# A change to a kernel

A Trainium2 kernel in Tile. Each change is traced through the code before it is run; then its result is given, and at the end why.

## The inputs

From the reference program:

~~~python
D_MODEL = 1024
BATCH = 1
SEQ = 256
DEPTH = 2
HEAD_DIM = 64
N_HEADS = D_MODEL // HEAD_DIM
N_HEADS_A = N_HEADS // 2
N_KV_A = N_HEADS_A // 4
N_HEADS_B = N_HEADS - N_HEADS_A
D_FF = 4 * D_MODEL
GRID_W = 64
AXIAL_THETA = 10000.0
ROPE_THETA = 500000.0
ROPE_DIM = HEAD_DIM // 4
BLOCK_Q = 128
DILATED_PATTERNS = ((128, 1), (512, 4), (2048, 16))
NORM_EPS = 1e-6
NEG_INF = -1e30
QA_W = N_HEADS_A * HEAD_DIM
KVA_W = N_KV_A * HEAD_DIM
QB_W = N_HEADS_B * HEAD_DIM
IN_W = QA_W + 2 * KVA_W + 3 * QB_W
MIX_W = QA_W + QB_W
D_MIX = D_MODEL
A_HEADS = (3 * D_MIX) // (8 * HEAD_DIM)
A_WIDTH = A_HEADS * HEAD_DIM
IDX_HEADS = 4
IDX_DIM = HEAD_DIM
DSA_TOPK_MAX = 256
B_HEADS = D_MIX // (4 * HEAD_DIM)
B_QK_DIM = HEAD_DIM // 2
B_WIDTH = B_HEADS * HEAD_DIM
SUBLN_EPS = 1e-5
C_HEADS = A_HEADS
C_WIDTH = C_HEADS * HEAD_DIM
MOBA_BLOCK = 256
MOBA_TOPK = 3
ROPE_FRACTION = 4
MAX_POS_OFFSET = 1024
Q_BLOCK = 128
MOBA_Q_BLOCK = 32
D_FF_2 = 2816
N_EXPERTS = 8
TOP_K_EXPERTS = 2
def setup_inputs(seed=0):
    out = dict(first_inputs(seed))
    for name, value in second_inputs(seed + 1).items():
        if name != "x":
            out[name + "_2"] = value
    return out
def setup_inputs(seed=0):
    import zlib
    import numpy as np
    out = dict(_drawn_inputs(seed))
    spreads = {}
    factors = {'q_norm': 4.516,
     'k_norm': 4.526,
     'out_norm_a': 2.868,
     'out_norm_b': 3.338,
     'diff_lambda_2': 8.0,
     'diff_subln_2': 8.0,
     'b_ada_2': 2.916,
     'g_attn_2': 8.0,
     'g_ffn_2': 7.713,
     'g_final_2': 5.496}
    for name, (base, spread) in spreads.items():
        noise = np.random.default_rng([zlib.crc32(name.encode()), seed]).standard_normal(out[name].shape)
        drawn = base * np.exp(spread * noise) if base else spread * noise
        out[name] = __import__('jax').numpy.asarray(drawn.astype(out[name].dtype))
    for name, factor in factors.items():
        out[name] = (out[name] * factor).astype(out[name].dtype)
    return out
~~~

## The kernel

This version passes the check below. Parts that the changes do not touch are left out, as marked.

~~~python
import itertools
import math
from contextlib import ExitStack, contextmanager
import numpy as np
import concourse.bass as bass
import concourse.tile as tile
from concourse import mybir
from concourse._compat import with_exitstack
F32 = mybir.dt.float32
F32R = mybir.dt.float32r
BF16 = mybir.dt.bfloat16
I32 = mybir.dt.int32
AF = mybir.ActivationFunctionType
ALU = mybir.AluOpType
AX = mybir.AxisListType
PSUM = bass.MemoryType.PSUM
DRAM = bass.MemoryType.DRAM
S = 256
D = 1024
DEPTH = 2
# ... lines 21 to 27 stand in the diff
D_FF = 2816
N_EXP = 8
MORE = {"at": {"cut": 1}, "ml": {"raw": 1}, "ff": {"cut": 1}, "mo": {}}
FF_GROUPS = ((0, 768), (768, 768), (1536, 640), (2176, 640))
def _shape_constants():
    f = np.float32
    t = np.arange(S)
    parts = {}
# ... lines 36 to 42 stand in the diff
    def tables(pos, half, theta):
        freqs = np.float32(theta) ** (-np.arange(half, dtype=f) / f(half))
        ang = (pos.astype(f)[:, None] * freqs.astype(f)[None, :]).astype(f)
        return np.cos(ang).astype(f), np.sin(ang).astype(f)
    cr, sr = tables(t // 64, 16, 10000.0)
    cc, sc = tables(t % 64, 16, 10000.0)
    cp, sp = tables(t, 8, 500000.0)
    def rows(a):
        return a.reshape(2, 128, -1).transpose(1, 0, 2).reshape(128, -1)
    parts["rope_a_c"] = rows(np.concatenate([cr, cr, cc, cc], 1))
    parts["rope_a_s"] = rows(np.concatenate([-sr, sr, -sc, sc], 1))
    parts["rope_b_c"] = rows(np.concatenate([cp, cp], 1))
    parts["rope_b_s"] = rows(np.concatenate([-sp, sp], 1))
    d = np.abs(t[:, None] - t[None, :])
    m = (d <= 64).astype(f) + ((d % 4 == 0) & (d <= 256)) + ((d % 16 == 0) & (d <= 1024))
# ... lines 58 to 64 left out
    return np.ascontiguousarray(np.concatenate([v.astype(f) for v in parts.values()], 1)), offs
# ... lines 66 to 69 left out
def kernel_body(ctx: ExitStack, tc: tile.TileContext, I, out, stop=99):
    nc = tc.nc
    V, A, T, SY = nc.vector, nc.scalar, nc.tensor, nc.sync
    const = ctx.enter_context(tc.tile_pool(name="const", bufs=1))
# ... lines 74 to 76 left out
    acts = ctx.enter_context(tc.tile_pool(name="acts", bufs=2))
    small = ctx.enter_context(tc.tile_pool(name="small", bufs=4))
# ... lines 79 to 81 left out
    dram = ctx.enter_context(tc.tile_pool(name="dram", bufs=1, space=DRAM))
    def bank_a():
        return psA.tile([128, 512], F32, name="pa")
    def bank_t():
        return psT.tile([128, 512], F32, name="pt")
# ... lines 87 to 90 left out
    def bcast(ap, n):
        return bass.AP(tensor=ap.tensor, offset=ap.offset, ap=[[0, 128], [1, n]])
    x = state.tile([128, 2, D], F32, name="x")
    for tb in range(2):
# ... lines 95 to 98 left out
    def kcol(name):
        o, n = _KOFF[name]
        return kc[:, o - b0:o - b0 + n]
    ident = kcol("ident")
# ... lines 103 to 124 left out
    ones = const.tile([128, 128], F32, name="ones")
    V.memset(ones, 1.0)
    c_act = const.tile([128, 8], F32, name="c_act")
    A.activation(c_act, col("c_2", 0), AF.Silu)
    mod_d = dram.tile([DEPTH, 6 * D], F32, name="mod_d")
    rings = {"raw": [wraw] * 5, "cut": [wcut] * 3}
    names = itertools.count()
    turn_of = {"raw": 0, "cut": 0}
    def ring(kind):
        turn_of[kind] += 1
        return rings[kind][turn_of[kind] % len(rings[kind])]
    @contextmanager
    def longer(**more):
        with ExitStack() as c:
            for kind, n in more.items():
                spare = c.enter_context(tc.tile_pool(name=f"{kind}{next(names)}", bufs=n))
                rings[kind] += [spare] * n
# ... lines 142 to 147 stand in the diff
        return t
    def cut(raw):
        shape = [int(s) for s in raw.shape]
        pool = ring("cut")
# ... lines 152 to 158 stand in the diff
        for k in range(n):
            T.matmul(ps, a[k][0], b[0][:, k], start=start and k == 0, stop=False)
            T.matmul(ps, a[k][1], b[0][:, k], start=False, stop=False)
        for k in range(n):
            T.matmul(ps, a[k][0], b[1][:, k], start=False, stop=stop and k == n - 1)
    sums = [None]
    def note(tb, c):
# ... lines 166 to 176 stand in the diff
        v = small.tile(shape, F32, name="nv")
        w = small.tile(shape, F32, name="nw")
        y = small.tile(shape, F32, name="ny")
        V.tensor_scalar(v, src, 1.0 / n, eps, op0=ALU.mult, op1=ALU.add)
        V.tensor_scalar(w.bitcast(I32), v.bitcast(I32), 1, None, op0=ALU.logical_shift_right)
        V.tensor_scalar(y.bitcast(I32), w.bitcast(I32), -1.0, float(0x5F3759DF), op0=ALU.mult, op1=ALU.add)
        for i in range(3):
            V.scalar_tensor_tensor(w, y, -0.5, v, op0=ALU.mult, op1=ALU.mult)
            V.tensor_tensor(out=w, in0=w, in1=y, op=ALU.mult)
            V.scalar_tensor_tensor(dst if i == 2 else y, w, 1.5, y, op0=ALU.add, op1=ALU.mult)
    def split(hi, lo, src, g=None, b=None):
        if b is not None:
            full = small.tile([128, int(src.shape[-1])], F32, name="full", bufs=2)
            A.activation(hi, src, AF.Identity, scale=g, bias=b)
            V.tensor_scalar(full, src, g, b, op0=ALU.mult, op1=ALU.add)
            V.tensor_tensor(out=lo, in0=full, in1=hi.bitcast(F32), op=ALU.subtract)
        elif g is not None:
            A.activation(hi, src, AF.Copy, scale=g)
            V.scalar_tensor_tensor(lo, src, g, hi.bitcast(F32), op0=ALU.mult, op1=ALU.subtract)
        else:
            A.activation(hi, src, AF.Copy)
            V.tensor_tensor(out=lo, in0=src, in1=hi.bitcast(F32), op=ALU.subtract)
    def feature_major(src, g, b=None):
        h = acts.tile([128, 8, 2, S], F32R, name="hT")
        for kp in range(4):
            ps = bank_t().rearrange("p (j t) -> p j t", j=2)
            for j in range(2):
                for tb in range(2):
                    k = 2 * kp + j
                    T.transpose(ps[:, j, tb * 128:tb * 128 + 128], src[:, tb, k * 128:k * 128 + 128], ident)
            for j in range(2):
                k = 2 * kp + j
                split(h[:, k, 0], h[:, k, 1], ps[:, j], g[:, k:k + 1], None if b is None else b[:, k:k + 1])
        return h
    def project(w, groups, h, evac):
        for c0, chunks in groups:
# ... lines 213 to 215 left out
            for cw in chunks:
                ps = [bank_o() for _ in range(2)]
                for kh in range(2):
                    parts = cut(raws[kh][:, :, o:o + cw])
                    for tb in range(2):
                        s = slice(tb * 128, tb * 128 + 128)
                        mm3(ps[tb][:, :cw], [(h[:, kt, 0, s], h[:, kt, 1, s]) for kt in range(4 * kh, 4 * kh + 4)],
                            parts, start=kh == 0, stop=kh == 1)
# ... lines 224 to 226 left out
    def down_piece(w, k0, nk, kn, ps, h, hk0):
        raw = load(w, k0 * 128, nk, 0, D)
        cuts = [cut(raw[:, :, c * 512:c * 512 + 512]) for c in range(2)]
        for tb in range(2):
# ... lines 231 to 256 left out
    def copy_out(dst, src):
        flip[0] ^= 1
        if flip[0]:
            A.activation(dst, src, AF.Copy)
        else:
            V.tensor_copy(dst, src)
# ... lines 263 to 278 left out
        for tb in range(2):
# ... lines 280 to 286 left out
        ps = bank_a().rearrange("p (t k) -> p t k", t=2)
        for tb in range(2):
# ... lines 289 to 291 left out
    def soft(work, ps, mask, scale, causal, name="P"):
# ... lines 293 to 296 left out
        for tb in range(2):
# ... lines 298 to 308 left out
        for tb in range(2):
# ... lines 310 to 312 left out
        ps = bank_t()
        blocks = [(0, 0), (0, 1), (1, 1)] if causal else [(0, 0), (0, 1), (1, 0), (1, 1)]
        n = 128 * len(blocks)
        for i, (kb, tb) in enumerate(blocks):
# ... lines 317 to 324 left out
    def ada_steps(ada_pool, c_wide, layer):
        w = I["w_ada_2"][layer]
        for sec in range(3):
# ... lines 328 to 333 left out
            for kp in range(4):
                ps = bank_t()
                for k in range(2):
                    kt = 2 * kp + k
                    raw = ring("raw").tile([128, 2048], F32, name="raw")
# ... lines 339 to 352 left out
    def second(c2, k2):
# ... lines 354 to 365 left out
        for tb in range(2):
            V.tensor_scalar(ang[:, tb], invf, pos[:, tb:tb + 1], None, op0=ALU.mult)
        V.tensor_scalar(trn, ang, 1.0 / (2.0 * math.pi), 12582912.0, op0=ALU.mult, op1=ALU.add)
        V.tensor_scalar(trn, trn, 12582912.0, None, op0=ALU.subtract)
# ... lines 370 to 378 left out
        A.activation(ang, ang, AF.Sin, scale=0.5)
        A.activation(trn, trn, AF.Sin, scale=-0.5, bias=half_pi)
        V.tensor_tensor(out=trn, in0=trn, in1=ang, op=ALU.mult)
        V.tensor_tensor(out=ang, in0=ang, in1=ang, op=ALU.mult)
# ... lines 383 to 394 left out
        for l in range(DEPTH):
            for i in range(2):
                V.scalar_tensor_tensor(lj, lv[:, l, 2 * i], 1.0, lv[:, l, 2 * i + 1], op0=ALU.mult, op1=ALU.mult,
                                       accum_out=lam[:, l, i:i + 1])
        A.activation(lam, lam, AF.Exp)
        nlam = km.tile([128, DEPTH], F32, name="nlam")
        lam_init = [0.8 - 0.6 * math.exp(-0.3 * l) for l in range(DEPTH)]
        for l in range(DEPTH):
            V.scalar_tensor_tensor(nlam[:, l:l + 1], lam[:, l, 1:2], -lam_init[l], lam[:, l, 0:1],
                                   op0=ALU.add, op1=ALU.subtract)
        def modulation(l):
            rows = k2.tile([48, 128], F32, name="mrows")
            SY.dma_start(rows, mod_d[l].rearrange("(r p) -> r p", p=128))
            mc = k2.tile([128, 6, 8], F32, name="mcols")
            ps = bank_t()
            T.transpose(ps[:, :48], rows, ident[:48, :48])
            V.tensor_copy(mc, ps[:, :48].rearrange("p (a k) -> p a k", a=6))
# ... lines 412 to 419 stand in the diff
            xs = acts.tile([128, 2, D], F32, name="xs", tag="hT")
# ... lines 421 to 426 stand in the diff
                    s = slice(c * 512, c * 512 + 512)
                    t = pool.tile([128, 512], F32, name="gadd", tag="P")
                    V.tensor_tensor(out=t, in0=po[tb, c], in1=gate[:, s], op=ALU.mult)
                    V.tensor_tensor(out=x[:, tb, s], in0=x[:, tb, s], in1=t, op=ALU.add)
                    note(tb, c)
        def mixer(l, mc):
            hT = feature_major(scaled(rstd()), mc[:, 1], mc[:, 0])
            with tc.tile_pool(name=f"mx{l}", bufs=2) as work:
                yhl = acts.tile([128, 8, 2, S], F32R, name="hT")
                pj = work.tile([128, 2, D_IN_2], F32, name="pj", bufs=1)
                def evac(ps, tb, c0, n):
                    A.activation(pj[:, tb, c0:c0 + n], ps, AF.Copy)
# ... lines 439 to 466 left out
                sel = work.tile([128, 2, S], F32, name="sel", bufs=1)
                for tb in range(2):
                    n = 128 * (tb + 1)
                    for r_ in range(8):
                        m8 = small.tile([128, 8], F32, name="m8")
# ... lines 472 to 539 left out
        def dense(l, j, mc):
            hT = feature_major(scaled(rstd()), mc[:, 4], mc[:, 3])
            with longer(**MORE["ff"]), tc.tile_pool(name=f"ff{l}", bufs=2) as work:
                po = banks4()
                pend = None
                for c0, n in FF_GROUPS:
                    uT = work.tile([128, 6, 2, S], F32R, name="uT")
                    sg = work.tile([128, 6, S], F32, name="sg")
                    def evac_gate(f, ps, sg=sg):
                        t = halves(work, ps)
                        s = work.tile([128, S], F32, name="s1")
                        V.tensor_tensor(out=s, in0=ps[:, :S], in1=t, op=ALU.add)
                        A.activation(sg[:, f], s, AF.Silu)
                    def evac_up(f, ps, sg=sg, uT=uT):
                        t = halves(work, ps)
                        s = work.tile([128, S], F32, name="s1")
                        V.tensor_tensor(out=s, in0=ps[:, :S], in1=t, op=ALU.add)
                        V.tensor_tensor(out=s, in0=s, in1=sg[:, f], op=ALU.mult)
                        split(uT[:, f, 0], uT[:, f, 1], s)
                    up_group(I["w_ff_gate_2"][j], c0, n, hT, evac_gate)
                    up_group(I["w_ff_up_2"][j], c0, n, hT, evac_up)
                    if pend:
                        down_rows(I["w_ff_down_2"][j], *pend, 22, po)
# ... lines 563 to 646 stand in the diff
                            T.transpose(ps[:, i, tb * 128:tb * 128 + 128], oh[:, tb, i].bitcast(F32), ident)
# ... lines 648 to 685 stand in the diff
                    for kh in range(2):
                        for wi_, w in enumerate((wg, wu)):
                            raw = load(w[e], kh * 512, 4, c0, n)
                            if between[2 * kh + wi_]:
                                between[2 * kh + wi_]()
                            for c in range(2):
                                mm3(ps[wi_, c][:, :m],
                                    [(hg[:, kt, 0, ei], hg[:, kt, 1, ei]) for kt in range(4 * kh, 4 * kh + 4)],
                                    cut(raw[:, :, c * m:c * m + m]), start=kh == 0, stop=kh == 1)
                    a = work.tile([128, 768], F32, name="act")
                    for c in range(2):
                        s = slice(c * m, c * m + m)
                        A.activation(a[:, s], ps[0, c][:, :m], AF.Silu)
                        V.tensor_tensor(out=a[:, s], in0=a[:, s], in1=ps[1, c][:, :m], op=ALU.mult)
                    return a
                def turn(a, n, put):
                    for f0 in range(0, n // 128, 4):
                        m = min(4, n // 128 - f0)
                        ps = bank_t().rearrange("p (f s) -> p f s", f=4)
                        for f in range(m):
                            T.transpose(ps[:, f], a[:, (f0 + f) * 128:(f0 + f) * 128 + 128], ident)
                        put(f0, m, ps[:, :m])
                def turned_parts(a, n):
                    aT = work.tile([128, 2, 6, 128], F32R, name="aT")
                    turn(a, n, lambda f0, m, ps: split(aT[:, 0, f0:f0 + m], aT[:, 1, f0:f0 + m], ps))
                    return aT
                def down(e, c0, n, aT, pd):
                    for k0 in range(0, n // 128, 3):
                        nk = min(3, n // 128 - k0)
                        raw = load(wd[e], c0 + k0 * 128, nk, 0, D)
                        for c in range(2):
# ... lines 717 to 729 stand in the diff
                for e in range(N_EXP):
                    if e % 2 == 0:
                        hg, back = ready.pop()
                        steps = prepare((e + 2, e + 3), ready) if e + 2 < N_EXP else iter(())
                    for gi, (c0, n) in enumerate(FF_GROUPS):
# ... lines 735 to 741 stand in the diff
                        if todo:
                            down(*todo[:3], aT[0], pd)
                            if gi == 0:
                                finish(e - 1, todo[3], pd)
                        if gi == 0:
                            pd = [bank_a() for _ in range(2)]
                        todo = (e, c0, n, back[:, e % 2])
# ... lines 749 to 812 stand in the diff
        last = c2.enter_context(tc.tile_pool(name="last", bufs=1))
        fin = last.tile([128, D], F32, name="fin2")
        SY.dma_start(fin, bcast(I["g_final_2"], D))
        rs = rstd()
        for tb in range(2):
            V.scalar_tensor_tensor(x[:, tb], x[:, tb], rs[:, tb:tb + 1], fin, op0=ALU.mult, op1=ALU.mult)
    with ExitStack() as c1:
        k1 = c1.enter_context(tc.tile_pool(name="k1", bufs=1))
        ada = ada_all(k1)
        o0, o1 = _span("rope_a_c", "mult")
        kb = k1.tile([128, o1 - o0], F32, name="kb")
        SY.dma_start(kb, I["konst"][:, o0:o1])
        def k1col(name):
            o, n = _KOFF[name]
            return kb[:, o - o0:o - o0 + n].rearrange("p (t k) -> p t k", t=2)
        qkn = k1.tile([128, 2, DEPTH, 64], F32, name="qkn")
        SY.dma_start(qkn[:, 0].rearrange("p l d -> p (l d)"), bcast(I["q_norm"], DEPTH * 64))
        SY.dma_start(qkn[:, 1].rearrange("p l d -> p (l d)"), bcast(I["k_norm"], DEPTH * 64))
        mult = k1col("mult")
        for tb in range(2):
            for c in range(2):
                note(tb, c)
        for l in range(DEPTH):
            rs = rstd()
            hT = feature_major(x, col("norm1", l))
            yhl = acts.tile([128, 8, 2, S], F32R, name="hT")
            po = {}
            with longer(**MORE["at"]), tc.tile_pool(name=f"at{l}", bufs=2) as work:
                pa = work.tile([128, 2, 768], F32, name="pja", bufs=1)
                pb = work.tile([128, 2, 1536], F32, name="pjb", bufs=1)
                def evac(ps, tb, c0, n):
                    dst = pa[:, tb, c0:c0 + n] if c0 < 768 else pb[:, tb, c0 - 768:c0 - 768 + n]
# ... lines 845 to 930 left out
            with longer(**MORE["ml"]), tc.tile_pool(name=f"ml{l}", bufs=2) as work:
                rs = rstd()
                r2 = small.tile([128, 2], F32, name="r2")
                V.tensor_tensor(out=r2, in0=rs, in1=rs, op=ALU.mult)
                hT = feature_major(x, col("norm2", l))
# ... lines 936 to 952 left out
                for tb in range(2):
                    for c in range(2):
                        s = slice(c * 512, c * 512 + 512)
                        V.scalar_tensor_tensor(x[:, tb, s], po[tb, c], r2[:, tb:tb + 1], x[:, tb, s],
                                               op0=ALU.mult, op1=ALU.add)
                        note(tb, c)
            if stop == 2 * l + 1:
                break
        if stop >= 2 * DEPTH:
            fin = c1.enter_context(tc.tile_pool(name="kf", bufs=1)).tile([128, D], F32, name="fin")
            SY.dma_start(fin, bcast(I["final_norm"], D))
            rs = rstd()
            for tb in range(2):
                for c in range(2):
                    s = slice(c * 512, c * 512 + 512)
                    V.scalar_tensor_tensor(x[:, tb, s], x[:, tb, s], rs[:, tb:tb + 1], fin[:, s], op0=ALU.mult,
                                           op1=ALU.mult)
                    note(tb, c)
    if stop > 2 * DEPTH:
        with ExitStack() as c2:
            k2 = c2.enter_context(tc.tile_pool(name="k2", bufs=1))
            second(c2, k2)
    SY.dma_start(out[0].rearrange("(t p) d -> p t d", p=128), x)
_INS = ['x', 'norm1', 'w_in', 'q_norm', 'k_norm', 'out_norm_a', 'out_norm_b', 'w_out', 'norm2', 'w_mlp_in',
        'w_mlp_out', 'final_norm', 'c_2', 'positions_2', 'w_in_2', 'w_out_2', 'diff_lambda_2', 'diff_subln_2',
        'w_ada_2', 'b_ada_2', 'g_attn_2', 'g_ffn_2', 'w_ff_gate_2', 'w_ff_up_2', 'w_ff_down_2', 'w_router_2',
        'w_exp_gate_2', 'w_exp_up_2', 'w_exp_down_2', 'g_final_2']
_OUTS = [((1, S, D), 'float32')]
def kernel(**inputs):
    import numpy as _np
    import concourse.bacc as _bacc
    import concourse.tile as _tile
    from concourse import mybir as _mybir
    from concourse.bass_utils import run_bass_kernel_spmd as _run
    nc = _bacc.Bacc("TRN2", target_bir_lowering=False, num_devices=1)
    arrays, args = {}, {}
    for name in _INS + ["konst"]:
        a = _KONST if name == "konst" else _np.ascontiguousarray(inputs[name])
        arrays[f"in_{name}_dram"] = a
        args[name] = nc.dram_tensor(f"in_{name}_dram", a.shape, _mybir.dt.from_np(a.dtype), kind="ExternalInput").ap()
    shape, dtype = _OUTS[0]
# ... lines 994 to 998 left out
~~~

## The check

Each version is built for the chip and then run in the instruction-level simulator with its race detector on. The run must end, and the outputs must be finite and agree with the reference within bounds. A version can fail by a data race, a semaphore race, a deadlock, NaN or inf, wrong values, a read of memory that it has not written, or a refusal by the build. The simulator fills memory that was never written with NaN and refuses most reads of bytes that still belong to an earlier tile. Tile gives a tile its slot at its first write; tiles of one tag take their slots in the order in which the code first writes them, while other ready work may be reordered; a deadlock over slots is found when the kernel is built.

## Change 1, to the kernel above

~~~diff
--- before.py
+++ after.py
@@ -21,7 +21,6 @@
 EPS = 1e-6
 NEG = -8e30
 GONE = -3e38
-WHERE = 1
 D_IN = 2304
 D_HID = 4096
 D_IN_2 = 2756
@@ -36,7 +35,7 @@
     parts["ident"] = np.eye(128, dtype=f)
     parts["tri"] = (t[:128, None] < t[None, :128]).astype(f)
     parts["iota"] = np.broadcast_to(np.arange(128, dtype=f), (128, 128))
-    parts["rev8"] = np.broadcast_to(8.0 - np.arange(8, dtype=f), (128, 8))
+    parts["four"] = (t[:128, None] % 32 == t[None, :8]).astype(f)
     def inv2(rot):
         return (1.0 / (np.float32(500000.0) ** (np.arange(0, rot, 2, dtype=f) / f(rot)))).astype(f)
     parts["invf"] = np.broadcast_to(np.concatenate([inv2(16), inv2(8)]), (128, 12))
@@ -142,6 +141,9 @@
             yield
             for kind, n in more.items():
                 del rings[kind][-n:]
+    front = {}
+    def behind(engine):
+        return tc.issue_after(front[engine].ins) if front.get(engine) is not None else ExitStack()
     def load(w, r0, nk, c0, n):
         t = ring("raw").tile([128, nk, n], F32, name="raw")
         SY.dma_start(t, w[r0:r0 + 128 * nk, c0:c0 + n].rearrange("(k p) n -> p k n", p=128))
@@ -152,7 +154,8 @@
         hi = pool.tile(shape, F32R, name="whi")
         lo = pool.tile(shape, F32R, name="wlo")
         A.activation(hi, raw, AF.Copy)
-        V.tensor_tensor(out=lo, in0=raw, in1=hi.bitcast(F32), op=ALU.subtract)
+        with behind("dve"):
+            V.tensor_tensor(out=lo, in0=raw, in1=hi.bitcast(F32), op=ALU.subtract)
         return hi, lo
     def mm3(ps, a, b, start, stop):
         n = len(a)
@@ -166,11 +169,27 @@
         if tb + c == 0:
             sums[0] = small.tile([128, 2, 2], F32, name="sums")
         j0 = small.tile([128, 512], BF16, name="junk", bufs=2)
-        A.activation(j0, x[:, tb, c * 512:c * 512 + 512], AF.Square, accum_out=sums[0][:, tb, c:c + 1])
-    def rstd():
+        A.activation(j0, x[:, tb, c * 512:c * 512 + 512], AF.Square,
+                     accum_out=sums[0][:, tb, c:c + 1])
+    def newton(v, n, out):
+        y = small.tile([128, 2], F32, name="ny1", bufs=8)
+        m = small.tile([128, 1], F32, name="nm1", bufs=8)
+        V.tensor_scalar(y[:, 0:1].bitcast(I32), v.bitcast(I32), -0.5,
+                        float(0x5F3759DF) + (math.frexp(n)[1] - 1) * 2.0 ** 23, op0=ALU.mult, op1=ALU.add)
+        V.tensor_scalar(m, v, -0.5 / (n * n), None, op0=ALU.mult)
+        for i in range(3):
+            V.scalar_tensor_tensor(y[:, 1:2], y[:, 0:1], m, y[:, 0:1], op0=ALU.mult, op1=ALU.mult)
+            last = V.scalar_tensor_tensor(out if i == 2 else y[:, 0:1], y[:, 1:2], 1.5, y[:, 0:1], op0=ALU.add,
+                                          op1=ALU.mult)
+        return last
+    def rstd(first=False):
         rs = small.tile([128, 2], F32, name="rs")
-        V.tensor_tensor(out=rs, in0=sums[0][:, :, 0], in1=sums[0][:, :, 1], op=ALU.add)
-        to_rstd(rs, rs, D, EPS)
+        for tb in range(2):
+            v = small.tile([128, 1], F32, name="nv1", bufs=8)
+            V.tensor_scalar(v, sums[0][:, tb, 0:1], sums[0][:, tb, 1:2], D * EPS, op0=ALU.add, op1=ALU.add)
+            last = newton(v, 32.0, rs[:, tb:tb + 1])
+        if first:
+            front["dve"] = last
         return rs
     def to_rstd(dst, src, n, eps):
         shape = [int(d) for d in dst.shape]
@@ -412,8 +431,8 @@
             for i, g in ((1, "g_attn_2"), (4, "g_ffn_2")):
                 V.scalar_tensor_tensor(mc[:, i], mc[:, i], 1.0, col(g, l), op0=ALU.add, op1=ALU.mult)
             return mc
-        def gate_row(pool, l, i, tag):
-            t = pool.tile([128, D], F32, name="gate_row", tag=tag)
+        def gate_row(pool, l, i, tag, **kw):
+            t = pool.tile([128, D], F32, name="gate_row", tag=tag, **kw)
             SY.dma_start(t, bcast(mod_d[l, i * D:i * D + D], D))
             return t
         def scaled(rs):
@@ -421,6 +440,19 @@
             for tb in range(2):
                 V.tensor_scalar(xs[:, tb], x[:, tb], rs[:, tb:tb + 1], None, op0=ALU.mult)
             return xs
+        def router_weights(j, mc):
+            w32 = k2.tile([128, 8, 32], F32, name="w32")
+            V.memset(w32, 0.0)
+            wr = k2.tile([128, 8, N_EXP], F32, name="wr")
+            SY.dma_start(wr, I["w_router_2"][j].rearrange("(k p) e -> p k e", p=128))
+            wb = k2.tile([128, 8, N_EXP], F32, name="wb")
+            for dst, m in ((w32[:, :, :N_EXP], mc[:, 4]), (wb, mc[:, 3])):
+                V.tensor_tensor(out=dst, in0=wr, in1=m[:, :, None].to_broadcast([128, 8, N_EXP]), op=ALU.mult)
+            ps = bank_t()
+            T.matmul(ps[:, :64], ones, wb.rearrange("p k e -> p (k e)"), start=True, stop=True)
+            base = k2.tile([128, N_EXP], F32, name="base")
+            V.tensor_reduce(base, ps[:, :64].rearrange("p (k e) -> p e k", k=8), axis=AX.X, op=ALU.add)
+            return w32, base
         def gated_add(pool, po, gate):
             for tb in range(2):
                 for c in range(2):
@@ -563,84 +595,95 @@
                     pend = (uT, c0 // 128, n // 128)
                 down_rows(I["w_ff_down_2"][j], *pend, 22, po)
                 gated_add(work, po, gate_row(work, l, 5, tag="sg"))
-        def experts(l, j, mc):
+        def experts(l, j, mc, w32, base):
             wg, wu, wd = I["w_exp_gate_2"][j], I["w_exp_up_2"][j], I["w_exp_down_2"][j]
             G, B = mc[:, 4], mc[:, 3]
-            iota, rev8 = kcol("iota"), kcol("rev8")
             with longer(**MORE["mo"]), tc.tile_pool(name=f"mo{l}", bufs=2) as work:
-                xhl = work.tile([128, 2, 2, D], F32R, name="xhl", bufs=1)
-                xs = scaled(rstd())
-                hT = feature_major(xs, G, B)
-                for tb in range(2):
-                    split(xhl[:, 0, tb], xhl[:, 1, tb], xs[:, tb])
-                wr = work.tile([128, 8, N_EXP], F32, name="wr", bufs=1)
-                SY.dma_start(wr, I["w_router_2"][j].rearrange("(k p) e -> p k e", p=128))
-                whi, wlo = cut(wr)
-                ps = bank_t()
-                for kt in range(8):
-                    T.matmul(ps[:N_EXP], whi[:, kt], hT[:, kt].rearrange("p a t -> p (a t)"), start=kt == 0,
-                             stop=False)
-                    T.matmul(ps[:N_EXP, :S], wlo[:, kt], hT[:, kt, 0], start=False, stop=kt == 7)
-                lt = work.tile([N_EXP, 2, S], F32, name="lt", tag="act")
-                V.tensor_copy(lt[:, 0], ps[:N_EXP, S:])
-                V.tensor_tensor(out=lt[:, 1], in0=ps[:N_EXP, :S], in1=lt[:, 0], op=ALU.add)
-                ps = bank_t()
-                for tb in range(2):
-                    T.transpose(ps[:, tb * 8:tb * 8 + 8], lt[:, 1, tb * 128:tb * 128 + 128], ident[:8, :8])
-                lg = work.tile([128, 2, 8], F32, name="lg", bufs=1)
-                V.tensor_copy(lg, ps[:, :16].rearrange("p (t e) -> p t e", t=2))
-                top = work.tile([128, 2, 2], F32, name="top", bufs=1)
-                pick = work.tile([128, 2, 2, 8], F32, name="pick", bufs=1)
-                key = work.tile([128, 2, 8], F32, name="key", bufs=1)
-                kmax = work.tile([128, 2], F32, name="kmax", bufs=1)
-                def wide(t):
-                    return t[:, :, None].to_broadcast([128, 2, 8])
+                count = work.tile([128, 2, 128], F32, name="count", bufs=1)
                 for i in range(2):
-                    V.tensor_reduce(top[:, i], lg, axis=AX.X, op=ALU.max)
-                    V.tensor_tensor(out=key, in0=lg, in1=wide(top[:, i]), op=ALU.is_equal)
-                    V.tensor_tensor(out=key, in0=key, in1=rev8[:, None, :].to_broadcast([128, 2, 8]), op=ALU.mult)
-                    V.tensor_reduce(kmax, key, axis=AX.X, op=ALU.max)
-                    V.tensor_tensor(out=pick[:, i], in0=key, in1=wide(kmax), op=ALU.is_equal)
-                    if i == 0:
-                        V.scalar_tensor_tensor(lg, pick[:, i], GONE, lg, op0=ALU.mult, op1=ALU.add)
-                cw = work.tile([128, 2, 8], F32, name="cw", bufs=1)
-                w12 = work.tile([128, 2, 2], F32, name="w12", bufs=1)
-                V.tensor_tensor(out=w12[:, 1], in0=top[:, 1], in1=top[:, 0], op=ALU.subtract)
-                A.activation(w12[:, 1], w12[:, 1], AF.Exp)
-                V.tensor_scalar(w12[:, 0], w12[:, 1], 1.0, None, op0=ALU.add)
-                V.reciprocal(w12[:, 0], w12[:, 0])
-                V.tensor_tensor(out=w12[:, 1], in0=w12[:, 1], in1=w12[:, 0], op=ALU.mult)
-                for tb in range(2):
-                    V.tensor_scalar(cw[:, tb], pick[:, 0, tb], w12[:, 0, tb:tb + 1], None, op0=ALU.mult)
-                    V.scalar_tensor_tensor(cw[:, tb], pick[:, 1, tb], w12[:, 1, tb:tb + 1], cw[:, tb], op0=ALU.mult,
-                                           op1=ALU.add)
+                    V.tensor_scalar(count[:, i], kcol("iota"), 1000.0 + 128.0 * i, None, op0=ALU.add)
+                two = work.tile([128, 2, 8], F32, name="two", bufs=1)
+                V.memset(two, -GONE)
                 one_b = work.tile([128, 2, 128], BF16, name="one_b", bufs=1)
                 V.tensor_copy(one_b[:, 0], kcol("tri"))
                 V.memset(one_b[:, 1], 1.0)
+                rows = acts.tile([128, 3, D], F32, name="rows", tag="hT")
+                for i, v in enumerate((mod_d[l, 4 * D:5 * D], mod_d[l, 3 * D:4 * D], I["g_ffn_2"][l])):
+                    SY.dma_start(rows[:, i], bcast(v, D))
+                V.scalar_tensor_tensor(rows[:, 0], rows[:, 0], 1.0, rows[:, 2], op0=ALU.add, op1=ALU.mult)
+                gate = gate_row(work, l, 5, "gate", bufs=1)
+                xT = acts.tile([128, 8, S], F32, name="xT", tag="hT")
+                for kp in range(4):
+                    ps = bank_t().rearrange("p (j t) -> p j t", j=2)
+                    for i in range(2):
+                        for tb in range(2):
+                            k = 2 * kp + i
+                            T.transpose(ps[:, i, tb * 128:tb * 128 + 128], x[:, tb, k * 128:k * 128 + 128], ident)
+                    A.activation(xT[:, 2 * kp:2 * kp + 2], ps, AF.Copy)
+                rs = rstd(True)
+                ps = bank_t()
+                for kt in range(8):
+                    c = 32 * (kt % 4)
+                    T.matmul(ps[c:c + 32, :S], w32[:, kt], xT[:, kt], start=kt < 4, stop=kt >= 4, tile_position=(0, c))
+                lt = work.tile([128, S], F32, name="lt", tag="act")
+                A.activation(lt, ps[:, :S], AF.Copy)
+                ps = bank_t()
+                for tb in range(2):
+                    T.matmul(ps[:, tb * 8:tb * 8 + 8], lt[:, tb * 128:tb * 128 + 128], kcol("four"), start=True,
+                             stop=True)
+                lg = work.tile([128, 2, 8], F32, name="lg", bufs=1)
+                for tb in range(2):
+                    V.scalar_tensor_tensor(lg[:, tb], ps[:, tb * 8:tb * 8 + 8], rs[:, tb:tb + 1], base, op0=ALU.mult,
+                                           op1=ALU.add)
+                m8 = work.tile([128, 2, 8], F32, name="m8r", bufs=1)
+                left = work.tile([128, 2, 8], F32, name="left", bufs=1)
+                for tb in range(2):
+                    V.max(m8[:, tb], lg[:, tb])
+                V.tensor_copy(two[:, :, 0:2], m8[:, :, 0:2])
+                for tb in range(2):
+                    V.match_replace(left[:, tb], two[:, tb], lg[:, tb], GONE)
                 sel = work.tile([128, 2, 8], BF16, name="sel", bufs=1)
-                V.tensor_tensor(out=sel, in0=pick[:, 0], in1=pick[:, 1], op=ALU.add)
+                V.tensor_scalar(sel, left, GONE, None, op0=ALU.is_equal)
                 ps = bank_t()
                 T.matmul(ps[:, 0:8], one_b[:, 0], sel[:, 0], start=True, stop=True)
                 T.matmul(ps[:, 8:16], one_b[:, 1], sel[:, 0], start=True, stop=False)
                 T.matmul(ps[:, 8:16], one_b[:, 0], sel[:, 1], start=False, stop=True)
                 T.matmul(ps[:, 16:24], one_b[:, 1], sel[:, 0], start=True, stop=False)
                 T.matmul(ps[:, 16:24], one_b[:, 1], sel[:, 1], start=False, stop=True)
-                slot = work.tile([128, 2, 2, 8], F32, name="slot", bufs=1)
-                V.scalar_tensor_tensor(slot[:, 0], ps[:, 0:16].rearrange("p (t e) -> p t e", t=2), 1000.0, sel,
+                slot = work.tile([128, 2, 8], F32, name="slot", bufs=1)
+                V.scalar_tensor_tensor(slot, ps[:, 0:16].rearrange("p (t e) -> p t e", t=2), 1000.0, sel,
                                        op0=ALU.add, op1=ALU.mult)
-                V.tensor_scalar(slot[:, 1], slot[:, 0], -1128.0, None, op0=ALU.add)
-                V.tensor_scalar(slot[:, 0], slot[:, 0], -1000.0, None, op0=ALU.add)
                 most = work.tile([128, 1], F32, name="most", bufs=1)
                 V.tensor_reduce(most, ps[:, 16:24], axis=AX.X, op=ALU.max)
                 most_i = work.tile([128, 1], I32, name="most_i", bufs=1)
                 V.tensor_copy(most_i, most)
-                acc = work.tile([128, 2, D], F32, name="acc", bufs=1)
+                V.tensor_scalar(m8[:, :, 2], m8[:, :, 0], -1.0, None, op0=ALU.mult)
+                cw = work.tile([128, 2, 8], F32, name="cw", bufs=1)
+                den = work.tile([128, 2], F32, name="den", bufs=1)
+                for tb in range(2):
+                    A.activation(left[:, tb], lg[:, tb], AF.Exp, bias=m8[:, tb, 2:3])
+                    V.scalar_tensor_tensor(cw[:, tb], left[:, tb], 1.0, sel[:, tb], op0=ALU.mult, op1=ALU.mult,
+                                           accum_out=den[:, tb:tb + 1])
+                V.reciprocal(den, den)
+                for tb in range(2):
+                    V.tensor_scalar(cw[:, tb], cw[:, tb], den[:, tb:tb + 1], None, op0=ALU.mult)
+                xhl = work.tile([128, 2, 2, D], F32R, name="xhl", bufs=1)
+                for c in range(2):
+                    for tb in range(2):
+                        s = slice(c * 512, c * 512 + 512)
+                        hi, lo = xhl[:, 0, tb, s], xhl[:, 1, tb, s]
+                        h = lo.bitcast(F32)
+                        V.scalar_tensor_tensor(h, x[:, tb, s], rs[:, tb:tb + 1], rows[:, 0, s], op0=ALU.mult,
+                                               op1=ALU.mult)
+                        V.tensor_tensor(out=h, in0=h, in1=rows[:, 1, s], op=ALU.add)
+                        A.activation(hi, h, AF.Copy)
+                        V.tensor_tensor(out=lo, in0=h, in1=hi.bitcast(F32), op=ALU.subtract)
                 def route(es, base):
                     n = len(es)
                     oh = work.tile([128, 2, n, 128], F32R, name="oh", bufs=1)
                     for tb in range(2):
                         for i, e in enumerate(es):
-                            V.tensor_scalar(oh[:, tb, i], iota, slot[:, base, tb, e:e + 1], None, op0=ALU.is_equal)
+                            V.tensor_scalar(oh[:, tb, i], count[:, base], slot[:, tb, e:e + 1], None, op0=ALU.is_equal)
                     ps = bank_t().rearrange("p (e t) -> p e t", e=2)
                     for i in range(n):
                         for tb in range(2):
@@ -648,38 +691,34 @@
                     back = work.tile([128, n, S], F32R, name="back")
                     A.activation(back, ps[:, :n], AF.Copy)
                     return oh, back
-                def gather(oh, n, put):
-                    for kp in range(4):
-                        ps = bank_t().rearrange("p (j s) -> p j s", j=2)
-                        for i in range(2):
-                            kt = 2 * kp + i
-                            for q in range(4):
-                                T.matmul(ps[:, i, :n * 128], xhl[:, q % 2, q // 2, kt * 128:kt * 128 + 128],
-                                         oh[:, q // 2].rearrange("p e s -> p (e s)"), start=q == 0, stop=q == 3)
-                        for i in range(2):
-                            put(2 * kp + i, ps[:, i, :n * 128])
-                        yield
+                def gather(oh, ps, kt, parts):
+                    order = [(q, tb) for q in parts for tb in range(2)]
+                    for i, (q, tb) in enumerate(order):
+                        T.matmul(ps, xhl[:, q, tb, kt * 128:kt * 128 + 128], oh[:, tb].rearrange("p e s -> p (e s)"),
+                                 start=i == 0, stop=i == len(order) - 1)
                 def prepare(es, into):
                     oh, back = route(es, 0)
                     yield
                     hg = acts.tile([128, 8, 2, 2, 128], F32R, name="hT")
-                    def put(kt, ps):
-                        split(hg[:, kt, 0].rearrange("p e s -> p (e s)"), hg[:, kt, 1].rearrange("p e s -> p (e s)"),
-                              ps, G[:, kt:kt + 1], B[:, kt:kt + 1])
                     into.append((hg, back))
-                    yield from gather(oh, 2, put)
-                def give_back(e, back, parts, first):
+                    for kt in range(8):
+                        ps = bank_t()
+                        for q in range(2):
+                            gather(oh, ps[:, q * 256:q * 256 + 256], kt, (q,))
+                        copy_out(hg[:, kt].rearrange("p q e s -> p (q e s)"), ps)
+                        if kt % 2:
+                            yield
+                def give_back(e, back, parts, last=False):
                     for tb in range(2):
                         s = slice(tb * 128, tb * 128 + 128)
                         for c in range(2):
                             ps = bank_t()
                             for i, y in enumerate(parts):
                                 T.matmul(ps, back[:, s], y[:, c], start=i == 0, stop=i == len(parts) - 1)
-                            dst = acc[:, tb, c * 512:c * 512 + 512]
-                            if first:
-                                V.tensor_scalar(dst, ps, cw[:, tb, e:e + 1], None, op0=ALU.mult)
-                            else:
-                                V.scalar_tensor_tensor(dst, ps, cw[:, tb, e:e + 1], dst, op0=ALU.mult, op1=ALU.add)
+                            dst = x[:, tb, c * 512:c * 512 + 512]
+                            V.scalar_tensor_tensor(dst, ps, cw[:, tb, e:e + 1], dst, op0=ALU.mult, op1=ALU.add)
+                            if last:
+                                note(tb, c)
                 def gate_up(e, c0, n, hg, ei, between):
                     m = n // 2
                     ps = banks4()
@@ -717,13 +756,16 @@
                             f = c0 // 128 + k0
                             mm3(pd[c], [(aT[:, 0, k], aT[:, 1, k]) for k in range(k0, k0 + nk)],
                                 cut(raw[:, :, c * 512:c * 512 + 512]), start=f == 0, stop=f + nk == 22)
-                def finish(e, back, pd):
+                def finish(e, back, pd, last=False):
                     pool = ring("cut")
                     yh = pool.tile([128, 2, 512], F32R, name="whi")
                     yl = pool.tile([128, 2, 512], F32R, name="wlo")
                     for c in range(2):
-                        split(yh[:, c], yl[:, c], pd[c])
-                    give_back(e, back, (yh, yl), e == 0)
+                        y = yl[:, c].bitcast(F32)
+                        V.tensor_tensor(out=y, in0=pd[c], in1=gate[:, c * 512:c * 512 + 512], op=ALU.mult)
+                        A.activation(yh[:, c], y, AF.Copy)
+                        V.tensor_tensor(out=yl[:, c], in0=y, in1=yh[:, c].bitcast(F32), op=ALU.subtract)
+                    give_back(e, back, (yh, yl), last)
                 ready, todo, pd, a = [], None, None, None
                 for _ in prepare((0, 1), ready):
                     pass
@@ -735,7 +777,7 @@
                         aT = []
                         between = [None] * 4
                         if todo:
-                            between[WHERE] = lambda a=a, todo=todo, aT=aT: aT.append(turned_parts(a, todo[2]))
+                            between[1] = lambda a=a, todo=todo, aT=aT: aT.append(turned_parts(a, todo[2]))
                         a = gate_up(e, c0, n, hg, e % 2, between)
                         if e % 2 == 1 or gi == 3:
                             next(steps, None)
@@ -749,64 +791,62 @@
                     if e % 2 == 1:
                         for _ in steps:
                             pass
-                gate = work.tile([128, D], F32, name="gate", bufs=1)
-                SY.dma_start(gate, bcast(mod_d[l, 5 * D:6 * D], D))
-                down(*todo[:3], turned_parts(a, n), pd)
-                finish(e, todo[3], pd)
                 crowd = nc.values_load(most_i[0:1, 0:1], min_val=0, max_val=S,
                                        skip_runtime_bounds_check_because="a count of the 256 tokens")
                 with tc.If(crowd > 128):
-                    for e in range(N_EXP):
-                        oh, back = route((e,), 1)
+                    for e_ in range(N_EXP):
+                        oh, back_ = route((e_,), 1)
                         hg = acts.tile([128, 8, 128], F32, name="hT")
-                        for _ in gather(oh, 1, lambda kt, ps: V.tensor_scalar(
-                                hg[:, kt], ps, G[:, kt:kt + 1], B[:, kt:kt + 1], op0=ALU.mult, op1=ALU.add)):
-                            pass
-                        pd = [bank_a() for _ in range(2)]
-                        for c0, n in FF_GROUPS:
-                            m = n // 2
+                        for kt in range(8):
+                            ps = bank_t()[:, :128]
+                            gather(oh, ps, kt, (0, 1))
+                            copy_out(hg[:, kt], ps)
+                        pd_ = [bank_a() for _ in range(2)]
+                        for c0_, n_ in FF_GROUPS:
+                            m = n_ // 2
                             ps = banks4()
                             for kh in range(2):
                                 for wi_, w in enumerate((wg, wu)):
-                                    raw = load(w[e], kh * 512, 4, c0, n)
+                                    raw = load(w[e_], kh * 512, 4, c0_, n_)
                                     for c in range(2):
                                         for k in range(4):
                                             T.matmul(ps[wi_, c][:, :m], hg[:, 4 * kh + k], raw[:, k, c * m:c * m + m],
                                                      start=kh + k == 0, stop=kh * k == 3)
-                            a = work.tile([128, 768], F32, name="act")
+                            a_ = work.tile([128, 768], F32, name="act")
                             for c in range(2):
                                 s = slice(c * m, c * m + m)
-                                A.activation(a[:, s], ps[0, c][:, :m], AF.Silu)
-                                V.tensor_tensor(out=a[:, s], in0=a[:, s], in1=ps[1, c][:, :m], op=ALU.mult)
+                                A.activation(a_[:, s], ps[0, c][:, :m], AF.Silu)
+                                V.tensor_tensor(out=a_[:, s], in0=a_[:, s], in1=ps[1, c][:, :m], op=ALU.mult)
                             aT = work.tile([128, 6, 128], F32, name="aT")
-                            turn(a, n, lambda f0, m, ps: V.tensor_copy(aT[:, f0:f0 + m], ps))
-                            for k0 in range(0, n // 128, 3):
-                                nk = min(3, n // 128 - k0)
-                                raw = load(wd[e], c0 + k0 * 128, nk, 0, D)
+                            turn(a_, n_, lambda f0, m, ps: V.tensor_copy(aT[:, f0:f0 + m], ps))
+                            for k0 in range(0, n_ // 128, 3):
+                                nk = min(3, n_ // 128 - k0)
+                                raw = load(wd[e_], c0_ + k0 * 128, nk, 0, D)
                                 for c in range(2):
                                     for k in range(nk):
-                                        f = c0 // 128 + k0 + k
-                                        T.matmul(pd[c], aT[:, k0 + k], raw[:, k, c * 512:c * 512 + 512],
+                                        f = c0_ // 128 + k0 + k
+                                        T.matmul(pd_[c], aT[:, k0 + k], raw[:, k, c * 512:c * 512 + 512],
                                                  start=f == 0, stop=f == 21)
                         y = ring("cut").tile([128, 2, 512], F32, name="whi")
                         for c in range(2):
-                            V.tensor_copy(y[:, c], pd[c])
-                        give_back(e, back[:, 0].bitcast(F32), (y,), False)
-                for tb in range(2):
-                    for c in range(2):
-                        s = slice(c * 512, c * 512 + 512)
-                        V.tensor_tensor(out=acc[:, tb, s], in0=acc[:, tb, s], in1=gate[:, s], op=ALU.mult)
-                        V.tensor_tensor(out=x[:, tb, s], in0=x[:, tb, s], in1=acc[:, tb, s], op=ALU.add)
-                        note(tb, c)
+                            V.tensor_tensor(out=y[:, c], in0=pd_[c], in1=gate[:, c * 512:c * 512 + 512], op=ALU.mult)
+                        give_back(e_, back_[:, 0].bitcast(F32), (y,))
+                down(*todo[:3], turned_parts(a, n), pd)
+                finish(e, todo[3], pd, True)
         for l in range(DEPTH):
             mc = modulation(l)
+            if l % 2:
+                routing = router_weights(l // 2, mc)
             mixer(l, mc)
             if stop == 5 + 2 * l:
                 kmix.close()
                 return
             if l == DEPTH - 1:
                 kmix.close()
-            (dense if l % 2 == 0 else experts)(l, l // 2, mc)
+            if l % 2 == 0:
+                dense(l, l // 2, mc)
+            else:
+                experts(l, l // 2, mc, *routing)
             if stop == 6 + 2 * l:
                 kmix.close()
                 return
~~~

### Trace

1. Hunks in order.
   - `WHERE` goes. Constant `rev8` becomes `four`, also [128,8].
   - `front`/`behind` are added, and `cut` wraps its subtract in `behind("dve")`.
   - `newton` is new and `rstd` is rewritten, with tags `nv1`, `ny1`, `nm1` (bufs 8).
   - `gate_row` takes `**kw`. `router_weights` is new, with k2 tiles `w32`, `wr`, `wb`, `base`.
   - `experts` gets a new routing: tiles `count`, `two`, `rows`, `xT`, `m8r`, `left`, `den`, plus `xhl` built token-major with gain and bias.
   - `gather`/`prepare` are rewritten. `give_back` adds into `x`; `acc` goes.
   - `finish` multiplies by `gate`.
   - The last `down` and `finish` move from before `tc.If` to after it, and the If's locals are renamed `e_`, `pd_`, `a_`, `back_`, `c0_`, `n_`.
   - The main loop calls `router_weights` for odd l.

2. `behind`. `front` is empty until `rstd(True)` runs inside `experts` at l=1. Until then an empty `ExitStack()` is the context. Afterwards each `cut` subtract gets an edge to `last`, an earlier instruction on the same engine. No `cut` is traced between the start of `experts` and `rstd(True)`, and the edge points backwards in the code. It closes.

3. `newton(v, 32.0, ...)`. `math.frexp(32)[1] - 1` is 5, so the seed bits gain 5·2^23, a factor of 32. v is sum + 1024·EPS, so the target 32/sqrt(v) equals 1/sqrt(sum/1024 + EPS). With m = -0.5v/1024, a step is (m·y·y + 1.5)·y, which is the right iteration. The integer is handled in fp32, rounding to about 128 units of the bit pattern, harmless for a seed. `y[:, 0:1]` is written before its first read, and i==2 writes `rs`. It closes.

4. Router. `w32` is zeroed, then columns 0..7 get wr·G. Matmul kt uses c = 32·(kt % 4), writing partitions c..c+31. kt 0..3 start and kt 4..7 accumulate. Does one start clear another group's bits? The Trainium skill's PSUM page puts the zero region at bank × written quadrants, and each c is its own quadrant, so no. `four` has a 1 where p % 32 == e, so the second matmul adds the four quadrants' row e per token. `lg = rs*(x·G·wr) + base`, with `base` the sum of B·wr over all features through `ones`. Values agree.

5. Selection. `two` is filled with 3e38, then entries 0..1 become the top two. `match_replace` writes GONE where those two are matched, and `sel` is 1 there. Is `left` overwritten before `sel` reads it? The Exp into `left` comes later in the code, and Tile tracks that write after read. `cw` is exp(lg − max)·sel divided by `den`, the softmax over two. `m8[:, :, 2]` is rewritten only after `two` has copied columns 0..1. `slot` is (pos + 1000)·sel, and `count[:, 0]` holds 1000..1127, `count[:, 1]` 1128..1255. An unselected token gives 0 and matches nothing. It closes.

6. `acts` tag `hT`, bufs 2. `rows` (12 KiB) and `xT` (8 KiB) take both slots. `xT` ends at the router matmuls and `rows` ends at `xhl`; the first `hg` follows. A `hT` tile from the dense layer or mixer has had its reads by then. No cycle here.

7. `give_back` on `x`. `x` is read by the `xT` transposes and by `xhl`, all traced before the first `give_back`, so Tile orders the later write. (ps)·cw + x, with gate already on y per feature, equals the former gate·acc + x. With `last`, `note` runs at (0,0), (0,1), (1,0), (1,1); tb + c == 0 makes a new `sums`. It closes on values.

8. The moved block. Are Python names clobbered? The If uses `e_`, `a_`, `n_`, `pd_`, `back_`, so `todo`, `a`, `n` = 640, `pd` and `e` = 7 survive. Names close.

9. Now what stays live across the If. For e=7, gi=0: `pd = [bank_a() for _ in range(2)]`. At gi=1, 2, 3 `down(*todo[:3], aT[0], pd)` writes blocks f=0..16. Blocks 17..21 (c0=2176, n=640) wait in `todo`. `stop=f + nk == 22` is reached only in the `down` after the If, and `finish` reads `pd` after that. So two PSUM tiles, half accumulated, are held through the whole If. Before the change `finish` ended them before the If.

10. What the If needs. `pd_ = [bank_a() for _ in range(2)]` wants two more tiles of the same tag `pa`. Both are first written in the first FF group and read only after the fourth. In the second group `ps = banks4()` needs four tiles: `ps[wi_, c]` for wi_ 0..1 and c 0..1, each begun at kh=0 and finished at kh=1, so all four are live at once. Each tile is [128, 512] float32, a whole bank of 2048 bytes, so two do not share a bank.

11. Count. `pd` 2 + `pd_` 2 + `banks4` 4 = 8 banks. `bank_t` is its own pool `psT`, with at least one bank. That is 9, and the PSUM page gives 8 banks per partition. The `bufs` of the pools (lines 79 to 81) and `banks4` (lines 87 to 90) are left out. The main loop itself needs 2 of `pa` beside four of `banks4` beside `psT`, which fits two, four and two. The total escapes only if `banks4` borrows from `psT`, which this count assumes it does not.

12. Can the scheduler lift the trailing `down` above the If to free `pd`? Its `load` takes a `raw` tile, and the If's `load` calls take `raw` tiles earlier. `MORE["mo"]` is `{}`, and `rings["raw"]` is `[wraw] * 5`, so they are one pool and one tag. Tiles of one tag are first written in code order, so the trailing raw tile comes after the If's. Also an If is scheduled as one unit, so no outside instruction can go in between. Hence `pd_` waits for the release of `pd`, that waits for the trailing `down`, and that waits for the If holding `pd_`.

13. Other tiles across the If. `a` holds one of two `act` slots and `back` one of two `back` slots. The If's tiles can reuse the other slot serially if slots come from a free pool. These need no more than two each and do not decide anything.

14. Does it matter that the If may not run? No: its instructions are traced and given slots whatever `crowd` is, so the cycle is met at build.

15. Weighing. The arithmetic of routing, gather, gate and `newton` holds, and no unwritten read appears. The certain-looking fault is the slot cycle of `pd` and `pd_` around `tc.If(crowd > 128)`. The remaining doubt is the unseen PSUM pool sizes. The forecast is a deadlock over slots found at build.

Verdict before the run: it deadlocks (chance of passing: 10 in 100).

### Result

The version deadlocked.

~~~text
DeadlockException: Deadlock detected!
Tile back_17502 (needed by I-17495, BassTileConditionalBlock from kernel.py::796) is waiting for a slot of tag 'back' (without tag= or offset=, a tile's tag is its name) of pool 'mo1' (bufs=2); only 1 of that tag's slots is held (by back_14783), but this control-flow block can't start until as many are free as its body uses.
If the tiles on a line above must be live at the same time, raise bufs= for their tag or give some of them another tag.
  line 1035, in kernel: with _tile.TileContext(nc) as tc:
~~~

## Trying a fix

The message names the block at line 796, `with tc.If(crowd > 128):`, as waiting for tag `back` of pool `mo1` (bufs=2). Its body calls `route` once per expert, eight times, so it uses both slots and starts only when both are free. `back_14783` holds one: likely the last pair's tile, kept in `todo[3]` and read by the trailing `finish`. That call now stands after the If, whose `back_17502` must get its slot first. Moving the two trailing lines set this off. Step 13 wrongly let the block reuse the other slot serially. `a` (tag `act`) and `pd` (tag `pa`) cross the If likewise. With the tags and `bufs` as they are, a repair must end all three before the block: separate tags would lengthen the list and cost PSUM. `note` must still follow the change that the If makes to `x`.

~~~diff
--- before.py
+++ after.py
@@ -792,4 +792,6 @@
                         for _ in steps:
                             pass
+                down(*todo[:3], turned_parts(a, n), pd)
+                finish(e, todo[3], pd)
                 crowd = nc.values_load(most_i[0:1, 0:1], min_val=0, max_val=S,
                                        skip_runtime_bounds_check_because="a count of the 256 tokens")
@@ -832,6 +834,7 @@
                             V.tensor_tensor(out=y[:, c], in0=pd_[c], in1=gate[:, c * 512:c * 512 + 512], op=ALU.mult)
                         give_back(e_, back_[:, 0].bitcast(F32), (y,))
-                down(*todo[:3], turned_parts(a, n), pd)
-                finish(e, todo[3], pd, True)
+                for tb in range(2):
+                    for c in range(2):
+                        note(tb, c)
         for l in range(DEPTH):
             mc = modulation(l)
~~~

With the trailing `down` and `finish` ahead of the If, `back`, `act` and `pa` have no tile that is read after the block, so all their slots can be freed before it starts. The tiles still crossing it, such as `gate`, `cw` and `xhl`, share no tag that its body allocates. The order matches the version that passed. The four `note` calls see the final `x`. Remaining risk: a fault in the new routing or in the `behind` edges that the build had not reached. Chance of passing: 87 in 100.

The patched version was refused by the build.

~~~text
DOES NOT COMPILE: [INTERNAL_ERROR] [NCC_INLA001] Unhandled exception with message: === BIR verification failed ===
Reason: Instruction output is consumed by FP32r matmult I-10400 but is not rounded to FP32r
Instruction: I-10370
Opcode: TensorScalarPtr
Instruction Source: (TensorScalarPtr: I-10370)Source Kernel "kernel:"File "kernel.py",line 676
Output index: 0
Argument AP:
Access Pattern: [[4096,128],[1,512]]
Offset: 2048
Memory Location: {xhl_10369}@SB<0,179968>(128x16384)#Internal DebugInfo: <xhl_10369||[128, 2, 2, 1024]>
[cut]
~~~

### A second try, on top of the first

The build now gets past the slots: the deadlock is gone, and a fault that it hid shows. The verifier refuses I-10370, a TensorScalarPtr at line 676. Its output is in `xhl_10369` at offset 2048, [1,512], the start of the lo half. It is the `scalar_tensor_tensor` that writes `h = lo.bitcast(F32)`, unrounded float32 in a tile that FP32r matmul I-10400 consumes. That `lo` is overwritten rounded later does not satisfy the verifier. The in-place add into `h` and `y = yl[:, c].bitcast(F32)` in `finish` slip alike. A repair must keep the unrounded value in a float32 tile, since rounding it would lose the low part. The `full` scratch of `split` serves, in 256-column pieces so that its slots need not grow. The message is cut after its `Memory Location` line.

~~~diff
--- before.py
+++ after.py
@@ -669,9 +669,9 @@
                     V.tensor_scalar(cw[:, tb], cw[:, tb], den[:, tb:tb + 1], None, op0=ALU.mult)
                 xhl = work.tile([128, 2, 2, D], F32R, name="xhl", bufs=1)
-                for c in range(2):
+                for c in range(4):
                     for tb in range(2):
-                        s = slice(c * 512, c * 512 + 512)
+                        s = slice(c * 256, c * 256 + 256)
                         hi, lo = xhl[:, 0, tb, s], xhl[:, 1, tb, s]
-                        h = lo.bitcast(F32)
+                        h = small.tile([128, 256], F32, name="full", bufs=2)
                         V.scalar_tensor_tensor(h, x[:, tb, s], rs[:, tb:tb + 1], rows[:, 0, s], op0=ALU.mult,
                                                op1=ALU.mult)
@@ -762,8 +762,11 @@
                     yl = pool.tile([128, 2, 512], F32R, name="wlo")
                     for c in range(2):
-                        y = yl[:, c].bitcast(F32)
-                        V.tensor_tensor(out=y, in0=pd[c], in1=gate[:, c * 512:c * 512 + 512], op=ALU.mult)
-                        A.activation(yh[:, c], y, AF.Copy)
-                        V.tensor_tensor(out=yl[:, c], in0=y, in1=yh[:, c].bitcast(F32), op=ALU.subtract)
+                        for o in (0, 256):
+                            s = slice(o, o + 256)
+                            y = small.tile([128, 256], F32, name="full", bufs=2)
+                            V.tensor_tensor(out=y, in0=pd[c][:, s], in1=gate[:, c * 512 + o:c * 512 + o + 256],
+                                            op=ALU.mult)
+                            A.activation(yh[:, c, s], y, AF.Copy)
+                            V.tensor_tensor(out=yl[:, c, s], in0=y, in1=yh[:, c, s].bitcast(F32), op=ALU.subtract)
                     give_back(e, back, (yh, yl), last)
                 ready, todo, pd, a = [], None, None, None
~~~

Every write to `xhl`, `yh` and `yl` now has an F32R output, so the verifier has nothing unrounded to refuse in them. Each `full` tile ends at its own subtract, so two slots serve any number in turn, and 256 float32 columns match what `split` already asks for. The arithmetic is unchanged. What remains is the router matmul with `tile_position` and the `behind` edges, which have not yet run in the simulator. Chance of passing: 82 in 100.

The patched version passed the check.

The run confirms that both build faults are gone; the patched version was not run on a chip. It cures the slot cycle and gives up the tail behind the If, leaving `last` in `finish` unused. The second patch moves only scratch: every write to `xhl`, `yh` and `yl` now has an F32R output, so it meets the verifier's rule, and the values consumed were already rounded, so it leaves the arithmetic as it was. The `pd` cycle is untested.

## Why change 1 failed

Tile starts a conditional block as one unit, and the first message states the rule: all the slots that its body uses for the tiles it allocates have to be free beforehand. The trailing `finish` cannot go first: it needs the trailing `down`, and both take tiles of tags (`raw`, `whi`, `pt`) that the block's body also takes, earlier in the code. Tiles of one tag are first written in code order. Before the change, `down` and `finish` stood above the If and freed `back`.

The second rule is the verifier's: an arithmetic instruction, like this TensorScalarPtr, that writes into a tile which an FP32r matmul consumes has to write it rounded, even where a rounded write follows.

On a chip. The build stops while the instructions are being ordered, so no program exists and nothing reaches a chip.

The trace in hindsight. The forecast was right, but by another tile: the trace blamed `pd`, while the message names `back`. Steps 9 and 12 found the pattern, tiles held across a block ordered as one unit, and step 14 that the build meets it whatever `crowd` is.

Step 13 is false: "do not decide anything". By the code, `act` is short of a slot in the same way, since `a` waits for the trailing `turned_parts`.

Steps 11 and 15 rest on the left-out PSUM pool sizes and a guess about `banks4`; no run tests the `pd` cycle, and the patched version ends `pd` before the block as well. The trace also passed over the float32 writes into `xhl`, which the deadlock hid until the first try. With both mended, the patched version passed, which bears out the arithmetic that steps 3 to 5 and 7 closed.

To carry over. When work is moved from before a `tc.If` to after it, list every tile that stays live across the block and compare, per tag, the slots still free with the slots the body uses; serial reuse inside the body does not lower the number needed at the start. Keep unrounded float32 scratch out of any tile that an FP32r matmul consumes, even where a rounded write follows.
